# A change to a kernel

A Trainium2 kernel in raw Bass. Each change is traced through the code before it is run; then its result is given, and at the end why.

## The inputs

From the reference program:

~~~python
D_MODEL = 1024
BATCH = 1
SEQ = 256
DEPTH = 2
PLE_DIM = 256
ROPE_THETA = 500000.0
NORM_EPS = 1e-6
Q_BLOCK = 128
DA_HEADS = 4
DA_DQK = 64
DA_DV = 2 * DA_DQK
DA_ROT = DA_DQK // 4
SSD_HEADS = 8
SSD_HEADDIM = 64
SSD_DINNER = SSD_HEADS * SSD_HEADDIM
SSD_GROUPS = 2
SSD_DSTATE = 128
SSD_CONV = 4
SSD_CHUNK = 128
SSD_CONV_DIM = SSD_DINNER + 2 * SSD_GROUPS * SSD_DSTATE
GLA_HEADS = 4
GLA_DK = 64
GLA_DV = 128
GLA_GATE_RANK = 16
GLA_GATE_NORMALIZER = 16.0
GLA_CHUNK = 64
DA_WIDTH = DA_HEADS * DA_DV
GLA_WIDTH = GLA_HEADS * GLA_DV
MIX_WIDTH = DA_WIDTH + SSD_DINNER + GLA_WIDTH
D_FF = -(-8 * D_MODEL // (3 * 256)) * 256
IN_SIZES = (
    DA_HEADS * 2 * DA_DQK,
    DA_HEADS * 2 * DA_DQK,
    DA_WIDTH,
    SSD_DINNER,
    SSD_CONV_DIM,
    SSD_HEADS,
    GLA_HEADS * GLA_DK,
    GLA_HEADS * GLA_DK,
    GLA_WIDTH,
    GLA_WIDTH,
    GLA_GATE_RANK,
)
IN_COLS = sum(IN_SIZES)
IN_SPLITS = tuple(int(v) for v in np.cumsum(IN_SIZES)[:-1])
DEPTH_2 = 4
def setup_inputs(seed=0):
    out = dict(first_inputs(seed))
    for name, value in second_inputs(seed + 1).items():
        if name != "x":
            out[name + "_2"] = value
    return out
def setup_inputs(seed=0):
    import zlib
    import numpy as np
    out = dict(_drawn_inputs(seed))
    spreads = {}
    factors = {'da_q_norm': 5.793,
     'da_k_norm': 5.641,
     'da_lambda_q1': 4.074,
     'da_lambda_k2': 3.647,
     'da_sub_norm': 5.756,
     'ssd_conv_b': 2.928,
     'ssd_norm': 4.26,
     'gla_b_gate': 8.0,
     'gla_norm': 7.303,
     'ffn_norm': 3.312,
     'norm_gain_2': 7.431,
     'moba_qk_gain_2': 8.0,
     'swa_qk_gain_2': 8.0,
     'swa_sinks_2': 200.0}
    for name, (base, spread) in spreads.items():
        noise = np.random.default_rng([zlib.crc32(name.encode()), seed]).standard_normal(out[name].shape)
        drawn = base * np.exp(spread * noise) if base else spread * noise
        out[name] = __import__('jax').numpy.asarray(drawn.astype(out[name].dtype))
    for name, factor in factors.items():
        out[name] = (out[name] * factor).astype(out[name].dtype)
    return out
~~~

## The kernel

This version passes the check below. Parts that the changes do not touch are left out, as marked.

~~~python
import math
from contextlib import ExitStack
import numpy as np
import concourse.bass as bass
from concourse import mybir
F32 = mybir.dt.float32
F32R = mybir.dt.float32r
BF16 = mybir.dt.bfloat16
I32 = mybir.dt.int32
ALU = mybir.AluOpType
ACT = mybir.ActivationFunctionType
AX = mybir.AxisListType.X
P = 128
D = 1024
KT = D // P
S = 256
# ... lines 17 to 19 left out
DEPTH = 2
# ... lines 21 to 28 left out
TWO_PI_PARTS = (6.28125, 0.0019340515136718750, 1.2556659146e-06)
def constants():
    p = np.arange(P)
    q = np.arange(P)
    ident = np.eye(P)
# ... lines 34 to 53 left out
    ang = (np.arange(S, dtype=np.float32)[None, :] * inv2[p % 32][:, None]).astype(np.float32)
    cos2, sin2 = np.cos(ang.astype(np.float64)), np.sin(ang.astype(np.float64))
    inv1 = (np.float32(500000.0) ** (-np.arange(0, 16, 2, dtype=np.float32) / np.float32(16))).astype(np.float32)
    inv = np.where(p % 64 < 16, inv1[p % 8], 0.0)[:, None]
# ... lines 58 to 60 left out
    at, cols = {}, 0
    for name, a in parts.items():
        at[name] = (cols, cols + a.shape[1])
        cols += a.shape[1]
    return np.concatenate([a.astype(np.float32) for a in parts.values()], 1), at
ATT_STEP = dict(v_copied=1, pv_done=1, y_ready=1, scores=2, qk_ready=1, y_high=1)
NORMED = dict(qk_sq=1, qk_ss=1, qk_rs=1, qk_n=1, qk_rot=1, negmax=2, exps=2)
KINDS = {
    "da": dict(ATT_STEP, **NORMED, p_ready=1, p_tr=1, pt_ready=1, y_sq=1, y_ss=1, y_rs=1, y_whole=1),
    "moba": dict(ATT_STEP, **NORMED, p_ready=2, p_tr=2, pt_ready=2),
# ... lines 71 to 77 stand in the diff
ADA_SLOTS = 4
ADA_BLOCK = ADA_SLOTS * P
ADA_BLOCKS = 6 * D // ADA_BLOCK
SLOT_MIX, SLOT_PLE, SLOT_ADA, SLOT_FF, SLOT_SMALL = 0, 2, 4, 8, 11
N_SLOTS = 15
# ... lines 83 to 89 left out
def schedule():
    phases, at = [], {}
    def phase(kind, counts, **more):
        phases.append((kind, dict(at), more))
        for k, v in counts.items():
            at[k] = at.get(k, 0) + v
# ... lines 96 to 115 left out
        counts.update(high2=0, unit_done2=0)
        phase("att", counts, att=kind, n=n, **more)
    def add(**more):
        phase("add", dict(x_ready=4), **more)
    def ffn(ada=None, **more):
        counts = dict(silu_ready=NF, mid=NF, mid_high=NF, mid_ready=NF, up_done=NF, down_done=NF,
                      w_high=3 * NF - 2, **slots(SLOT_FF, [NF - 1, NF - 1, NF]))
        if ada is not None:
            counts.update(ada_sums=ADA_BLOCKS, ada_stored=ADA_BLOCKS, **slots(SLOT_ADA, [ADA_BLOCKS] * ADA_SLOTS))
        start = dict(at)
        phase("ffn", counts, ada=ada, **more)
        return start
# ... lines 128 to 133 stand in the diff
        for g in range(2):
            phase("gla", dict(GLA, **slots(SLOT_MIX, [1] * 8), **slots(SLOT_SMALL + 1, [1])), layer=l, g=g)
        add(gate=None, last=("slot7", 1))
        norm(gain=("ffn", l), split="ffn", layer=l, stack=1)
        ada_at = ffn(ada=l, layer=l, stack=1)
        add(gate=None, last=("down_done", 0))
        phase("ada_units", {}, ada=l, start=ada_at)
        phase("ple", dict(ple_t=1, ple_tc=1, ple_s=KT, ple_d=KT, x_ready=4,
# ... lines 142 to 145 left out
        kind = ("sb", "moba", "swa")[l % 3]
# ... lines 147 to 149 left out
        attention(kind, 8, layer=l)
        if ada_at:
            phase("ada_end", {}, ada=l + 1, start=ada_at)
        add(gate=(l, 2), last=("unit_done3", 0))
# ... lines 154 to 158 left out
        add(gate=(l, 5), last=("down_done", 0))
    phase("store", dict())
    return phases
def two_stacks(nc, a, table_dram, cols, out):
    phases = schedule()
    ctx = ExitStack()
    with ctx:
        ctx.enter_context(nc.allow_non_contiguous_dma(reason="small parameters"))
        def sb(name, shape, dt=F32):
            return ctx.enter_context(nc.sbuf_tensor(name, shape, dt))
        const = sb("const", [P, table_dram.shape[1]])
# ... lines 170 to 176 left out
        pcol = sb("pcol", [P, 4, P])
        ada_bias = pcol[:, 2:4, :]
        lam_in = sb("lam_in", [P, DEPTH, 4, 64])
        lam_tmp = sb("lam_tmp", [P, DEPTH, 2, 64])
        lam = sb("lam", [P, DEPTH, 4])
        neg_lam = sb("neg_lam", [P, DEPTH])
        da_gain = sb("da_gain", [P, DEPTH])
        dt_bias = sb("dt_bias", [P, DEPTH, 8])
        a_neg = sb("a_neg", [P, DEPTH, 8])
        wg2 = sb("wg2", [16, DEPTH, 256])
        sinks = sb("sinks", [P, 16])
        a_log = sb("a_log", [P, DEPTH, 8])
        skip_all = sb("skip_all", [P, DEPTH, 8])
        skip = sb("skip", [P, DEPTH, 4])
        c_act = sb("c_act", [P, KT])
        mod = sb("mod", [P, DEPTH_2, ADA_TILES])
        mod_gain = sb("mod_gain", [P, DEPTH_2, 2, KT])
        pos_i = sb("pos_i", [P, S], I32)
        cos1 = sb("cos1", [P, S])
        sin1 = sb("sin1", [P, S])
        rs = sb("rs", [P, S])
# ... lines 198 to 200 left out
        ang, turns = qk[:, 0:256], qk[:, 256:512]
        ang2 = qkc[:, 0:256]
        ce, xdt = qk, qkc.rearrange("p (t h d) -> p t h d", t=TT, h=4)
        prow = sq2[:, :].rearrange("p (n c) -> p n c", n=4)
# ... lines 205 to 217 left out
        ysq = sb("ysq", [P, 512])
        ada_part, ada_rows = qkc, ysq
        conv, xbc = (x_rows[:, n, :].rearrange("p (j s) -> p j s", j=4) for n in range(2))
        z_sb = sb("z_sb", [P, 2, S])
# ... lines 222 to 242 left out
        acc = ctx.enter_context(nc.psum_tensor("acc", [P, KT, S], F32))
        bank = ctx.enter_context(nc.psum_tensor("bank", [P, 4, 512], F32))
        names = sorted({k for _, at, _ in phases for k in at if not k.startswith(("slot", "extra", "high", "unit_done"))})
        sem = {k: ctx.enter_context(nc.semaphore(k)) for k in names}
        slot_full = [ctx.enter_context(nc.semaphore(f"slot_full{n}")) for n in range(N_SLOTS)]
        slot_used = [ctx.enter_context(nc.semaphore(f"slot_used{n}")) for n in range(N_SLOTS)]
        slot_high = [ctx.enter_context(nc.semaphore(f"slot_high{n}")) for n in range(SLOT_FF)]
        unit_done = [ctx.enter_context(nc.semaphore(f"unit_done{n}")) for n in range(SLOT_FF)]
        loaded = ctx.enter_context(nc.semaphore("loaded"))
# ... lines 252 to 254 left out
        params_turned = ctx.enter_context(nc.semaphore("params_turned"))
        params_ready = ctx.enter_context(nc.semaphore("params_ready"))
        x_turned = ctx.enter_context(nc.semaphore("x_turned"))
        rows_ready = ctx.enter_context(nc.semaphore("rows_ready"))
        small_ready = ctx.enter_context(nc.semaphore("small_ready"))
        small_exp = ctx.enter_context(nc.semaphore("small_exp"))
        cact_ready = ctx.enter_context(nc.semaphore("cact_ready"))
        rope_ready = ctx.enter_context(nc.semaphore("rope_ready"))
        reduced = ctx.enter_context(nc.semaphore("reduced"))
        stored = ctx.enter_context(nc.semaphore("stored"))
        def C(name, lo=0, hi=None):
            b, e = cols[name]
            return const[:, b + lo:(e if hi is None else b + hi)]
        def B(n, lo=0, hi=512):
            return bank[:, n, lo:hi]
# ... lines 270 to 279 left out
        CONV_B, C_ROW, SSD_G = 96, 112, 120
        CONV_W, B_GATE, GLA_G, DA_SUB, DA_Q, DA_K, MOBA_G, SWA_G = 0, 64, 68, 70, 72, 74, 76, 78
# ... lines 282 to 285 left out
        def rows(n, lo, hi):
# ... lines 287 to 292 left out
        loads = [
# ... lines 294 to 322 left out
        def _(sp):
# ... lines 324 to 334 left out
            for kind, at, ph in phases:
# ... lines 336 to 339 left out
                if kind == "att":
# ... lines 341 to 364 left out
                    else:
# ... lines 366 to 374 left out
                        last = ph["n"] - 1
# ... lines 376 to 398 left out
                elif kind == "ffn":
# ... lines 400 to 416 left out
                    with sp.Fori(0, NF // 2 - 1) as i:
                        cols = [sp.snap((2 * i + b) * P + P) for b in range(2)]
                        rows = [sp.snap((2 * i + b) * P) for b in range(2)]
# ... lines 420 to 446 left out
        def _(pe):
            for n in range(N_SLOTS):
                pe.sem_inc(slot_used[n], 1)
            def wk(n, k):
                return wslot[:, n, P * k:P * k + P]
            def feature_tile(n, dst, uses, at=None):
                pe.wait_ge(slot_full[n], uses)
                for k in range(KT):
                    if at is not None:
                        pe.wait_ge(sem["h_ready"], at + k + 1)
                    mm = pe.matmul(dst, wk(n, k), hT[:, k, :], start=(k == 0), stop=(k == KT - 1))
                mm.then_inc(slot_used[n], 1)
                return mm
            def token_tiles(n, dst, uses):
# ... lines 461 to 464 left out
                mm.then_inc(slot_used[n], 1)
# ... lines 466 to 469 left out
            def ada_sum(at, block):
                s = SLOT_ADA + ADA_SLOTS - 1
                pe.wait_ge(slot_used[s], at.get(f"slot{s}", 0) + block + 2)
# ... lines 473 to 478 left out
            def split_tile(n, part, dst, ready, first=None):
                pe.wait_ge(slot_used[n], ready)
# ... lines 481 to 493 left out
            def add_out(n, y, tiles=range(KT), free=True):
                for m in tiles:
                    mm = pe.matmul(acc[:, m, :], wk(n, m), y, start=False, stop=False, skip_group_check=True)
                if free:
                    mm.then_inc(slot_used[n], 1)
            pe.wait_ge(consts_ready, 1)
            pe.wait_ge(x_loaded, 32)
            ident = C("ident")
            for m in range(KT):
                for t in range(TT):
                    mm = pe.transpose(acc[:, m, P * t:P * t + P], x_rows[:, t, P * m:P * m + P], ident)
# ... lines 505 to 511 stand in the diff
                n = ph["n"]
                g = lambda k: at.get(k, 0)
                normed = att != "sb"
# ... lines 515 to 557 left out
                def proj_v(i, t):
                    if t == 0:
                        loads = 32 if att == "swa" else 16
                        pe.wait_ge(slot_full[2], 16 * (g("slot2") + g("extra2")) + loads * (i + 1))
                        if isinstance(i, int):
                            pe.wait_ge(sem["h_ready"], g("h_ready"))
# ... lines 564 to 571 left out
                def out_sums(i):
                    pe.wait_ge(sem["y_sq"], g("y_sq") + i + 1)
                    pe.matmul(B(2, 0, 256), C("ones"), ysq[:, 0:256], start=True, stop=True).then_inc(sem["y_ss"], 1)
                def out(i):
                    pe.wait_ge(slot_used[3], g("slot3") + i + 2)
                    pe.wait_ge(sem["y_ready"], g("y_ready") + i + 1)
                    split_out(PART_DOWN).then_inc(unit_done[3], 1)
                def whole(i, first, prior):
# ... lines 580 to 611 left out
                last = n - 1
# ... lines 613 to 618 left out
            for kind, at, ph in phases:
                g = lambda k: at.get(k, 0)
                full = lambda n: 16 * (g(f"slot{n}") + g(f"extra{n}") + 1)
                if kind == "norm":
                    for k in range(KT):
                        if k % 2 == 0:
                            pe.wait_ge(sem["squares"], g("squares") + k // 2 + 1)
                        mm = pe.matmul(B(0, 0, 256), C("ones"), sqT[:, k, :], start=(k == 0), stop=(k == KT - 1))
                    mm.then_inc(sem["sumsq"], 1)
                    clear_acc()
# ... lines 629 to 636 stand in the diff
                    for t in range(TT):
                        for k in range(KT):
# ... lines 639 to 646 stand in the diff
                    for t in range(TT):
                        for h in range(4):
                            i = 4 * t + h
                            mm = pe.matmul(B(t, P * h, P * h + P), da[:, i:i + 1].broadcast_to([P, P]), C("upto"),
                                           start=True, stop=True)
                    mm.then_inc(sem["ssd_cum"], 1)
                    pe.wait_ge(sem["ssd_act"], g("ssd_act") + 1)
                    for t in range(TT):
                        for j in range(2):
                            mm = pe.transpose(B(2, 256 * t + P * j, 256 * t + P * j + P), xbc[:, j, P * t:P * t + P], ident)
                    mm.then_inc(sem["ssd_xtok"], 1)
                    pe.wait_ge(sem["ssd_cumc"], g("ssd_cumc") + 1)
                    pe.transpose(B(3, 128, 256), xbc[:, 2, 0:P], ident)
                    for t in range(TT):
# ... lines 661 to 666 stand in the diff
                    pe.wait_ge(sem["ssd_m"], g("ssd_m") + 1)
                    pe.wait_ge(sem["ssd_stc"], g("ssd_stc") + 1)
                    for h in range(4):
                        j, r = h // 2, slice(64 * (h % 2), 64 * (h % 2) + 64)
                        for t in range(TT):
                            mm = pe.matmul(bank[r, 2, 256 * j + P * t:256 * j + P * t + P], xdt[:, t, h, :],
                                           mt[:, t, P * h:P * h + P], start=True, stop=(t == 0))
# ... lines 674 to 683 stand in the diff
                        add_out(6 + j, y_sb[:, 256 * j:256 * j + 256])
                elif kind == "gla":
                    gg = ph["g"]
                    pe.wait_ge(slot_full[SLOT_SMALL + 1], full(SLOT_SMALL + 1))
                    for k in range(KT):
# ... lines 689 to 696 stand in the diff
                    for n in range(2):
                        token_tiles(2 + n, lambda t: B(1, 256 * t + P * n, 256 * t + P * n + P), full(2 + n))
                    for n in range(2):
                        feature_tile(4 + n, B(2, 256 * n, 256 * n + 256), full(4 + n))
                    pe.wait_ge(sem["gla_kee"], g("gla_kee") + 1)
                    pe.wait_ge(sem["gla_ev"], g("gla_ev") + 1)
                    for t in range(TT):
                        mm = pe.transpose(B(2, P * t, P * t + P), qkc[:, P * t:P * t + P], ident)
# ... lines 705 to 714 left out
                    for c in range(3):
                        t, r = c // 2, slice(64 * (c % 2), 64 * (c % 2) + 64)
                        for hh in range(2):
                            d = slice(64 * hh, 64 * hh + 64)
                            dst = bank[d, 3, 0:P] if c == 1 else bank[d, 2, 256 + 64 * c:384 + 64 * c]
# ... lines 720 to 735 left out
                    pe.matmul(B(2), C("ones"), ysq[:, :], start=True, stop=True).then_inc(sem["gla_ss"], 1)
                    pe.wait_ge(sem["gla_yn"], g("gla_yn") + 1)
                    for j in range(2):
                        pe.wait_ge(slot_full[6 + j], full(6 + j))
                        add_out(6 + j, y_sb[:, 256 * j:256 * j + 256])
                elif kind == "ffn":
                    ada = ph["ada"]
                    def up(f, b, first=False):
                        for n in range(2):
                            s = SLOT_FF + n
                            pe.wait_ge(slot_used[s], g(f"slot{s}") + f + 1)
# ... lines 747 to 782 left out
                elif kind == "ple":
# ... lines 784 to 791 left out
                    def ple_tile(i, b, reused):
# ... lines 793 to 799 left out
                        mm.then_inc(slot_used[s], 1)
# ... lines 801 to 805 left out
                        mm.then_inc(slot_used[s], 1)
# ... lines 807 to 819 left out
        def _(act):
            act.dma_start(x_rows[:, :, :], a["x"][0].rearrange("(t p) d -> p t d", p=P)).then_inc(x_loaded, 16)
            act.dma_start(const[:, :], table_dram).then_inc(x_loaded, 16)
            for dst, src in loads:
                act.dma_start(dst, src).then_inc(loaded, 16)
            def copy(dst, src):
                return act.activation(dst, src, ACT.Copy)
            def inverse_root(dst, src, n):
                act.activation(dst, src, ACT.Ln, scale=1.0 / n, bias=epst[:, 0:1])
                act.drain()
                return act.activation(dst, dst, ACT.Exp, scale=-0.5)
            def log_one_plus_exp(tmp, src, scale=1.0):
                act.activation(tmp, src, ACT.Abs, scale=scale)
                act.drain()
                act.activation(tmp, tmp, ACT.Exp, scale=-1.0)
                act.drain()
                return act.activation(tmp, tmp, ACT.Ln, bias=1.0)
# ... lines 837 to 851 stand in the diff
                act.wait_ge(slot_full[n], loads)
                copy(w_hi[:, part, :], wslot[:, n, :]).then_inc(slot_high[n], 1)
            def unit_loads(at, att, n, i):
                return 16 * (at.get(f"slot{n}", 0) + at.get(f"extra{n}", 0)) + (32 if att == "swa" and n == 1 else 16) * (i + 1)
            def attention(ph, at):
# ... lines 857 to 860 left out
                def whole(i, prior, more=True):
# ... lines 862 to 867 left out
                    if prior is not None:
                        for hh in range(heads):
                            if att == "sb":
                                act.wait_ge(sem["sb_la"], g("sb_la") + 2 * prior + hh + 1)
                                act.activation(pt[:, hh, :], pr[:, hh, :], ACT.Exp).then_inc(sem["sb_exp"], 1)
# ... lines 873 to 878 left out
                    if prior is not None:
                        act.wait_ge(sem["pv_done"], g("pv_done") + prior + 1)
                        if att == "da":
                            act.activation(ysq[:, 0:256], B(1, 0, 256), ACT.Square).then_inc(sem["y_sq"], 1)
                        else:
                            copy(y_hi[:, 0:256], B(3, 0, 256)).then_inc(sem["y_high"], 1)
                    if i is not None:
                        act.wait_ge(slot_used[2], g("slot2") + i + 2)
                        copy(v_sb[:, :, 0:P], B(1, 256, 512).rearrange("p (t d) -> p t d", t=TT)).then_inc(sem["v_copied"], 1)
                    if prior is not None and att == "da":
                        act.wait_ge(sem["y_ss"], g("y_ss") + prior + 1)
                        inverse_root(rs[:, :], B(2, 0, 256), P).then_inc(sem["y_rs"], 1)
# ... lines 891 to 920 left out
            def high(n, part, loads):
                act.wait_ge(slot_full[n], loads)
                copy(w_hi[:, part, :], wslot[:, n, :]).then_inc(sem["w_high"], 1)
            for kind, at, ph in phases:
                g = lambda k: at.get(k, 0)
                if kind == "norm":
# ... lines 927 to 938 left out
                    inverse_root(rs[:, :], B(0, 0, 256), D).then_inc(sem["rstd"], 1)
                    if ph["split"]:
                        gain = ph["gain"]
                        for k in range(KT):
                            if gain[0] == "two":
                                act.wait_ge(sem["h_scaled"], g("h_scaled") + k + 1)
                                c = 24 * gain[2] + k
                                ins = act.activation(h_hi[:, k, :], sqT[:, k, :], ACT.Identity, bias=mod[:, gain[1], c:c + 1])
                            else:
# ... lines 948 to 953 stand in the diff
                    act.wait_ge(sem["ssd_u"], g("ssd_u") + 1)
                    act.activation(dts[:, 1, :], dts[:, 0, :], ACT.Abs)
                    act.drain()
                    act.activation(dts[:, 2, :], dts[:, 1, :], ACT.Exp, scale=-1.0)
# ... lines 958 to 966 stand in the diff
                    act.activation(dif[:, 0, :], dif[:, 0, :], ACT.Exp).then_inc(sem["ssd_dec"], 1)
# ... lines 968 to 973 stand in the diff
                    inverse_root(rs[:, :], B(3, 0, 256), 256).then_inc(sem["ssd_rs"], 1)
                elif kind == "gla":
                    act.wait_ge(slot_used[SLOT_SMALL + 1], g(f"slot{SLOT_SMALL + 1}") + 2)
# ... lines 977 to 980 left out
                    act.activation(sq2[:, 0:256], rs2[:, 0:256], ACT.Exp, scale=1.0 / 16)
                    act.activation(sq2[:, 256:512], rs2[:, 0:256], ACT.Exp, scale=-1.0 / 16)
                    act.wait_ge(sem["gla_ked"], g("gla_ked") + 1)
                    act.activation(qkn[:, 256:512], rs2[:, 256:512], ACT.Exp, scale=1.0 / 16).then_inc(sem["gla_e"], 1)
                    act.wait_ge(slot_used[3], g("slot3") + 2)
                    copy(v_sb[:, :, :], B(1).rearrange("p (t d) -> p t d", t=TT))
                    act.wait_ge(slot_used[5], g("slot5") + 2)
                    act.activation(silu_g[:, :, :], B(2).rearrange("p (j s) -> p j s", j=2), ACT.Silu).then_inc(sem["gla_ev"], 1)
# ... lines 989 to 994 left out
                elif kind == "ffn":
                    act.preload_act_table(ACT.Silu)
                    def step(f, b, more=True, first=False):
# ... lines 998 to 1002 left out
                        act.activation(silu_g[:, b, :], B(b, 0, 256), ACT.Silu).then_inc(sem["silu_ready"], 1)
# ... lines 1004 to 1015 left out
                elif kind == "ple":
# ... lines 1017 to 1021 left out
                    with act.Fori(0, KT // 2) as i:
                        for b in range(2):
                            s = SLOT_PLE + b
                            act.wait_ge(slot_used[s], g(f"slot{s}") + i + 2)
# ... lines 1026 to 1028 left out
        def _(dve):
            def stt(out, x, scalar, y, op0=ALU.mult, op1=ALU.mult):
                return dve.scalar_tensor_tensor(out=out, in0=x, scalar=scalar, in1=y, op0=op0, op1=op1)
            dve.memset(zero[:, :], 0.0)
            dve.memset(epst[:, :], EPS)
            dve.memset(attm[:, :, :], 0.0).then_inc(consts_ready, 1)
            dve.wait_ge(x_turned, 1)
            for q in range(4):
# ... lines 1037 to 1079 stand in the diff
                   .then_inc(slot_used[n], 1)
            def attention(ph, at):
                att, n, l = ph["att"], ph["n"], ph["layer"]
                g = lambda k: at.get(k, 0)
                mix_low = lambda n, part, i: low_of(n, part, g(f"high{n}") + i + 1)
                if att != "sb":
                    gains = qk_gains(att, l)
                    cos, sin = (cos1[:, :], sin1[:, :]) if att == "da" else (C("cos2"), C("sin2"))
                    mask = C("window") if att == "swa" else C("causal")
                def end_softmax(i):
                    if att == "sb":
# ... lines 1091 to 1094 left out
                        for hh in range(2):
                            dve.wait_ge(sem["sb_exp"], g("sb_exp") + 2 * i + hh + 1)
                            dve.tensor_tensor(pt[:, hh, :], pt[:, hh, :], C("past"), ALU.mult).then_inc(sem["pt_ready"], 1)
# ... lines 1098 to 1106 left out
                    for hh in range(1 if att == "da" else 2):
                        dve.tensor_scalar(pr[:, hh, 0:128], pr[:, hh, 0:128], rinv[:, 2 * hh:2 * hh + 1], None, ALU.mult)
                        last = dve.tensor_scalar(pr[:, hh, 128:384], pr[:, hh, 128:384], rinv[:, 2 * hh + 1:2 * hh + 2],
                                                 None, ALU.mult)
                        if att != "da":
                            last.then_inc(sem["p_ready"], 1)
# ... lines 1113 to 1117 left out
                def out_low(i):
                    dve.wait_ge(sem["y_high"], g("y_high") + i + 1)
                    dve.tensor_tensor(y_lo[:, 0:256], y_sb[:, 0:256] if att == "da" else B(3, 0, 256), y_hi[:, 0:256],
                                      ALU.subtract).then_inc(sem["y_ready"], 1)
                def end_da(i):
                    dve.wait_ge(sem["y_rs"], g("y_rs") + i + 1)
                    stt(y_sb[:, 0:256], B(1, 0, 256), da_gain[:, l:l + 1], rs[:, :]).then_inc(sem["y_whole"], 1)
                def whole(i, prior, more=True):
# ... lines 1126 to 1128 left out
                    if i is not None and att != "sb":
                        dve.wait_ge(sem["qk_rs"], g("qk_rs") + i + 1)
                        stt(qkn[:, 0:256], B(0, 0, 256), gains[0], rs2[:, 0:256])
                        stt(qkn[:, 256:512], B(0, 256, 512), gains[1], rs2[:, 256:512]).then_inc(sem["qk_n"], 1)
# ... lines 1133 to 1192 left out
            def ada_unit(at, ada, i, n, waits):
                s = SLOT_ADA + n
                for j in range(2):
# ... lines 1196 to 1200 left out
                    if k == 0:
                        last = dve.tensor_scalar(ada_part[:, :], w, c, None, ALU.mult)
                    else:
                        if k == KT - 1 and waits:
                            ada_store(at, ada, i - 1)
                        last = stt((ada_rows if k == KT - 1 else ada_part)[:, :], w, c, ada_part[:, :], ALU.mult, ALU.add)
                last.then_inc(slot_used[s], 1)
# ... lines 1208 to 1213 left out
            def low(n, part, count):
                dve.wait_ge(sem["w_high"], count)
                dve.tensor_tensor(w_lo[:, part, :], wslot[:, n, :], w_hi[:, part, :], ALU.subtract).then_inc(slot_used[n], 1)
            for kind, at, ph in phases:
                g = lambda k: at.get(k, 0)
                if kind == "norm":
# ... lines 1220 to 1227 left out
                    dve.wait_ge(sem["rstd"], g("rstd") + 1)
                    shifted = gain[0] == "two"
                    shift = lambda k: mod[:, gain[1], 24 * gain[2] + k:24 * gain[2] + k + 1]
                    def h_low(k):
# ... lines 1232 to 1234 left out
                        else:
                            ins = dve.tensor_tensor(h_lo[:, k, :], hT[:, k, :], h_hi[:, k, :], ALU.subtract)
                        ins.then_inc(sem["h_parts"], 1)
                    for k in range(KT + 2):
                        if k < KT:
                            stt((sqT if shifted else hT)[:, k, :], xT[:, k, :], w[:, k:k + 1], rs[:, :])\
                                .then_inc(sem["h_scaled" if shifted else "h_ready"], 1)
                        if k >= 2:
                            h_low(k - 2)
# ... lines 1244 to 1249 stand in the diff
                    l, gr = ph["layer"], ph["g"]
                    tile_of = (2 * gr, 2 * gr + 1, 4 + gr, 6 + gr)
                    wcol = lambda w, j: pcol[:, 1, 32 * l + 8 * w + tile_of[j]:32 * l + 8 * w + tile_of[j] + 1]
                    for half in range(2):
                        dve.wait_ge(slot_used[1 + 2 * half], g(f"slot{1 + 2 * half}") + 2)
                        for w in range(3, -1, -1):
                            for j in (2 * half, 2 * half + 1):
                                src = B(half, 256 * (j % 2), 256 * (j % 2) + 256)
                                if w == 3:
                                    cb = CONV_B + 8 * l + tile_of[j]
                                    last = dve.tensor_scalar(conv[:, j, :], src, wcol(3, j), pcol[:, 0, cb:cb + 1], ALU.mult, ALU.add)
                                else:
                                    lag = 3 - w
                                    last = stt(conv[:, j, lag:S], src[:, 0:S - lag], wcol(w, j), conv[:, j, lag:S], ALU.mult, ALU.add)
                            if w:
                                dve.drain()
                    last.then_inc(sem["ssd_conv"], 1)
                    u, ab, e, ln, m, dt, lost, da = (dts[:, n, :] for n in range(8))
                    dve.wait_ge(slot_used[SLOT_SMALL], g(f"slot{SLOT_SMALL}") + 2)
                    halves4 = lambda ap: ap.rearrange("p (t h) -> p t h", t=TT)
                    dve.tensor_tensor(halves4(u), halves4(B(3, 0, 8)), per_tile(dt_bias[:, l, 4 * gr:4 * gr + 4], 2), ALU.add)\
                       .then_inc(sem["ssd_u"], 1)
                    dve.drain()
                    dve.tensor_scalar(m, u, 0.0, None, ALU.max)
                    dve.wait_ge(sem["ssd_ln"], g("ssd_ln") + 1)
# ... lines 1275 to 1284 left out
                    dve.tensor_tensor(halves4(da), halves4(dt), per_tile(a_neg[:, l, 4 * gr:4 * gr + 4], 2), ALU.mult)\
                       .then_inc(sem["ssd_da"], 1)
                    dve.wait_ge(sem["ssd_cum"], g("ssd_cum") + 1)
                    dve.tensor_copy(cum[:, :], B(3, 16, 24)).then_inc(sem["ssd_cumc"], 1)
# ... lines 1289 to 1291 left out
                    for t in range(TT):
                        for h in range(4):
                            last = dve.tensor_scalar(dif[:, t, P * h:P * h + P], B(t, P * h, P * h + P),
                                                     cum[:, 4 * t + h:4 * t + h + 1], 0.0, ALU.subtract, ALU.min)
                        last.then_inc(sem["ssd_dif"], 1)
                    dve.wait_ge(sem["ssd_xtok"], g("ssd_xtok") + 1)
# ... lines 1298 to 1303 left out
                    dve.wait_ge(sem["ssd_cb"], g("ssd_cb") + 1)
                    dve.tensor_copy(b_tok[:, :], B(3, 128, 256))
                    dve.tensor_tensor(cbm[:, :, :], B(3, 256, 512).rearrange("p (t s) -> p t s", t=TT),
                                      per_tile(C("upto"), TT), ALU.mult).then_inc(sem["ssd_xe"], 1)
# ... lines 1308 to 1312 left out
                    dve.tensor_tensor(four(ce[:, :]), four(ce[:, :]), per_tile(xbc[:, 3, P:S], 4), ALU.mult)\
                       .then_inc(sem["ssd_m"], 1)
                    dve.wait_ge(sem["ssd_st"], g("ssd_st") + 1)
                    dve.tensor_copy(prev[:, :], B(3, 256, 512)).then_inc(sem["ssd_stc"], 1)
                    dve.wait_ge(sem["ssd_y"], g("ssd_y") + 1)
                    for j in range(2):
                        c = 2 * gr + j
# ... lines 1320 to 1325 stand in the diff
                    for j in range(2):
                        c = SSD_G + 4 * l + 2 * gr + j
                        y = y_sb[:, 256 * j:256 * j + 256]
                        last = stt(y, y, pcol[:, 0, c:c + 1], rs[:, :])
                    last.then_inc(sem["ssd_yn"], 1)
                elif kind == "gla":
# ... lines 1332 to 1335 left out
                    dve.tensor_scalar(u, B(3, 256, 512), pcol[:, 1, c:c + 1], None, ALU.add).then_inc(sem["gla_u"], 1)
# ... lines 1337 to 1342 left out
                    dve.tensor_tensor_scan(bc, C("keep"), ls, 0.0, ALU.mult, ALU.add).then_inc(sem["gla_scan"], 1)
                    dve.drain()
                    chunks = lambda ap: ap.rearrange("p (c s) -> p c s", c=4)
                    dve.tensor_tensor(chunks(rs2[:, 256:512]), chunks(bc)[:, :, 63:64].broadcast_to([P, 4, 64]), chunks(bc),
                                      ALU.subtract).then_inc(sem["gla_ked"], 1)
                    dve.wait_ge(sem["gla_e"], g("gla_e") + 1)
                    dve.wait_ge(slot_used[1], g("slot1") + 2)
# ... lines 1350 to 1355 left out
                    for r in (0, 64):
                        view = lambda ap: ap[r:r + 64].rearrange("p h (t s) -> p h t s", t=TT)[:, :, :, r:r + 64]
                        tri = C("tri64")[r:r + 64].unsqueeze(1).unsqueeze(1).broadcast_to([64, 2, TT, 64])
                        last = dve.tensor_tensor(view(attm[:, :, :]), view(bank[:, 0:2, 0:256]), tri, ALU.mult)
                    last.then_inc(sem["gla_attm"], 1)
# ... lines 1361 to 1372 left out
                elif kind == "add":
                    last, freed = ph["last"]
                    done = slot_used[int(last[4:])] if last[:4] == "slot" else \
                        unit_done[int(last[9:])] if last[:4] == "unit" else sem[last]
                    dve.wait_ge(done, g(last) + freed)
                    for q in range(4):
                        if ph["gate"] is None:
                            last = dve.tensor_tensor(xT[:, 2 * q:2 * q + 2, :], xT[:, 2 * q:2 * q + 2, :],
                                                     acc[:, 2 * q:2 * q + 2, :], ALU.add)
                        else:
                            l, part = ph["gate"]
                            for m in (2 * q, 2 * q + 1):
                                last = stt(xT[:, m, :], acc[:, m, :], mod[:, l, 8 * part + m:8 * part + m + 1], xT[:, m, :],
# ... lines 1386 to 1433 left out
                elif kind == "store":
                    dve.wait_ge(x_turned, 2)
                    for t in range(TT):
                        last = dve.tensor_copy(x_rows[:, t, :], acc[:, 4 * t:4 * t + 4, :].rearrange("p m s -> p (m s)"))
# ... lines 1438 to 1443 left out
def kernel(**inputs):
# ... lines 1445 to 1454 left out
    table, cols = constants()
    table_dram = nc.inline_tensor(table, "table").ap()
# ... lines 1457 to 1460 left out
~~~

## The check

Each version is built for the chip and then run in the instruction-level simulator with its race detector on. The run must end, and the outputs must be finite and agree with the reference within bounds. A version can fail by a data race, a semaphore race, a deadlock, NaN or inf, wrong values, a read of memory that it has not written, or a refusal by the build. The simulator fills memory that was never written with NaN and refuses most reads of bytes that still belong to an earlier tile.

## Change 1, to the kernel above

~~~diff
--- before.py
+++ after.py
@@ -71,7 +71,7 @@
     "swa": dict(ATT_STEP, **NORMED, p_ready=2, p_tr=2, pt_ready=2),
     "sb": dict(ATT_STEP, s_read=2, sb_log=2, sb_spm=2, sb_later=2, sb_la=2, sb_exp=2, pt_ready=2),
 }
-SSD = dict.fromkeys("""ssd_conv ssd_u ssd_ln ssd_da ssd_act ssd_cum ssd_cumc ssd_xtok ssd_cb ssd_xe ssd_st
+SSD = dict.fromkeys("""ssd_z ssd_conv ssd_u ssd_ln ssd_da ssd_act ssd_cum ssd_cumc ssd_xtok ssd_cb ssd_xe ssd_st
                        ssd_m ssd_stc ssd_y ssd_yg ssd_sq ssd_ss ssd_rs ssd_yn""".split(), 1) | dict(ssd_dif=2, ssd_dec=2)
 GLA = dict.fromkeys("""gla_lr gla_pgk gla_u gla_ls gla_scan gla_ked gla_e gla_ev gla_dec gla_kee gla_tr gla_kt gla_att
                        gla_attm gla_states gla_st gla_o gla_sq gla_ss gla_rs gla_yn""".split(), 1)
@@ -128,6 +128,8 @@
     phase("setup", dict(x_ready=4))
     for l in range(DEPTH):
         norm(gain=("attn", l), split="att", att="da")
+        if l == 0:
+            phase("setup_2", {})
         attention("da", 4, layer=l)
         for g in range(2):
             phase("ssd", dict(SSD, **slots(SLOT_MIX, [1] * 8), **slots(SLOT_SMALL, [1])), layer=l, g=g)
@@ -505,7 +507,7 @@
             mm.then_inc(x_turned, 1)
             pe.wait_ge(loaded, 16 * len(loads))
             for n, rows in enumerate((P, N_B, 96, 96)):
-                mm = pe.transpose(B(0, P * n, P * n + rows), prow[0:rows, n, :], const[0:rows, cols["ident"][0]:cols["ident"][0] + rows])
+                mm = pe.transpose(B(2, P * n, P * n + rows), prow[0:rows, n, :], const[0:rows, cols["ident"][0]:cols["ident"][0] + rows])
             mm.then_inc(params_turned, 1)
             def attention(ph, at, first_h):
                 att = ph["att"]
@@ -629,8 +631,9 @@
                 elif kind == "att":
                     attention(ph, at, True)
                 elif kind == "ssd":
-                    for n in range(2):
-                        mm = feature_tile(n, B(0, 256 * n, 256 * n + 256), full(n))
+                    if ph["g"] == 0:
+                        for n in range(2):
+                            feature_tile(n, B(0, 256 * n, 256 * n + 256), full(n))
                     for n in range(2):
                         feature_tile(2 + n, B(1, 256 * n, 256 * n + 256), full(2 + n))
                     pe.wait_ge(slot_full[SLOT_SMALL], full(SLOT_SMALL))
@@ -639,8 +642,6 @@
                             mm = pe.matmul(B(3, 4 * t, 4 * t + 4), hT[:, k, P * t:P * t + P], wsmall[:, 0, 4 * k:4 * k + 4],
                                            start=(k == 0), stop=(k == KT - 1))
                     mm.then_inc(slot_used[SLOT_SMALL], 1)
-                    for n in range(2):
-                        feature_tile(4 + n, B(2, 256 * n, 256 * n + 256), full(4 + n))
                     pe.wait_ge(sem["ssd_da"], g("ssd_da") + 1)
                     da = dts[:, 7, :]
                     pe.matmul(B(3, 16, 24), C("upto"), da, start=True, stop=True)
@@ -661,6 +662,9 @@
                         mm = pe.matmul(B(3, 256 + P * t, 384 + P * t), xbc[:, 2, P * t:P * t + P], xbc[:, 3, P * t:P * t + P],
                                        start=True, stop=True)
                     mm.then_inc(sem["ssd_cb"], 1)
+                    pe.wait_ge(sem["ssd_dif"], g("ssd_dif") + 1)
+                    for n in range(2):
+                        feature_tile(4 + n, B(0, 256 * n, 256 * n + 256), full(4 + n))
                     pe.wait_ge(sem["ssd_xe"], g("ssd_xe") + 1)
                     pe.matmul(B(3, 256, 512), b_tok[:, :], xe[:, :, :].rearrange("p h d -> p (h d)"), start=True, stop=True)\
                         .then_inc(sem["ssd_st"], 1)
@@ -674,10 +678,13 @@
                         mm = pe.matmul(bank[r, 2, 256 * j + P:256 * j + 256], prev[:, 64 * h:64 * h + 64],
                                        ce[:, P * h:P * h + P], start=False, stop=True)
                     mm.then_inc(sem["ssd_y"], 1)
+                    pe.wait_ge(sem["ssd_z"], g("ssd_z") + 1)
+                    feature_tile(0, B(0, 0, 256), full(0) + 16)
                     pe.wait_ge(sem["ssd_sq"], g("ssd_sq") + 1)
                     for j in range(2):
                         mm = pe.matmul(B(3, 0, 256), C("ones"), ysq[:, 256 * j:256 * j + 256], start=(j == 0), stop=(j == 1))
                     mm.then_inc(sem["ssd_ss"], 1)
+                    feature_tile(1, B(0, 256, 512), full(1) + 16)
                     pe.wait_ge(sem["ssd_yn"], g("ssd_yn") + 1)
                     for j in range(2):
                         pe.wait_ge(slot_full[6 + j], full(6 + j))
@@ -689,8 +696,9 @@
                         mm = pe.matmul(bank[0:16, 3, 0:256], wsmall[:, 1, 16 * k:16 * k + 16], hT[:, k, :],
                                        start=(k == 0), stop=(k == KT - 1))
                     mm.then_inc(slot_used[SLOT_SMALL + 1], 1)
-                    for n in range(2):
-                        feature_tile(n, B(0, 256 * n, 256 * n + 256), full(n))
+                    if gg == 1:
+                        for n in range(2):
+                            feature_tile(n, B(0, 256 * n, 256 * n + 256), full(n))
                     pe.wait_ge(sem["gla_lr"], g("gla_lr") + 1)
                     pe.matmul(B(3, 256, 512), wg2[0:16, ph["layer"], P * gg:P * gg + P], qkc[0:16, 0:256],
                               start=True, stop=True).then_inc(sem["gla_pgk"], 1)
@@ -837,15 +845,6 @@
             def load_p(l):
                 act.dma_start(p_rows[:, :, :], a["p"][l, 0].rearrange("(t p) d -> p t d", p=P)).then_inc(p_loaded, 16)
             LN_EXP = "natural_log_exp_and_others"
-            act.preload_act_table_set(LN_EXP)
-            act.wait_ge(small_ready, 1)
-            act.activation(lam[:, :, 2:4], lam[:, :, 0:2], ACT.Exp)
-            act.activation(a_neg[:, :, :], a_log[:, :, :], ACT.Exp).then_inc(small_exp, 1)
-            act.wait_ge(rope_ready, 1)
-            act.activation(sin1[:, :], turns[:, :], ACT.Sin)
-            act.activation(cos1[:, :], ang2[:, :], ACT.Sin).then_inc(rope_ready, 1)
-            act.wait_ge(params_ready, 1)
-            act.activation(c_act[:, :], pcol[:, 0, C_ROW:SSD_G], ACT.Silu).then_inc(cact_ready, 1)
             act.wait_ge(x_turned, 1)
             load_p(0)
             def mix_high(n, part, loads):
@@ -948,6 +947,16 @@
                                 act.wait_ge(sem["h_ready"], g("h_ready") + k + 1)
                                 ins = copy(h_hi[:, k, :], hT[:, k, :])
                             ins.then_inc(sem["h_high"], 1)
+                elif kind == "setup_2":
+                    act.wait_ge(small_ready, 1)
+                    act.activation(lam[:, :, 2:4], lam[:, :, 0:2], ACT.Exp)
+                    act.activation(a_neg[:, :, :], a_log[:, :, :], ACT.Exp).then_inc(small_exp, 1)
+                    act.wait_ge(rope_ready, 1)
+                    act.activation(sin1[:, :], turns[:, :], ACT.Sin)
+                    act.activation(cos1[:, :], ang2[:, :], ACT.Sin).then_inc(rope_ready, 1)
+                    act.wait_ge(params_ready, 1)
+                    act.activation(c_act[:, :], pcol[:, 0, C_ROW:SSD_G], ACT.Silu).then_inc(cact_ready, 1)
+                    act.preload_act_table_set(LN_EXP)
                 elif kind == "att":
                     attention(ph, at)
                 elif kind == "ssd":
@@ -958,9 +967,7 @@
                     act.drain()
                     act.activation(dts[:, 3, :], dts[:, 2, :], ACT.Ln, bias=1.0).then_inc(sem["ssd_ln"], 1)
                     act.wait_ge(sem["ssd_conv"], g("ssd_conv") + 1)
-                    act.activation(xbc[:, :, :], conv[:, :, :], ACT.Silu)
-                    act.wait_ge(slot_used[5], g("slot5") + 2)
-                    act.activation(z_sb[:, :, :], B(2).rearrange("p (j s) -> p j s", j=2), ACT.Silu).then_inc(sem["ssd_act"], 1)
+                    act.activation(xbc[:, :, :], conv[:, :, :], ACT.Silu).then_inc(sem["ssd_act"], 1)
                     act.preload_act_table_set(LN_EXP)
                     act.wait_ge(sem["ssd_dif"], g("ssd_dif") + 1)
                     act.activation(wexp[:, :], wend[:, :], ACT.Exp)
@@ -968,6 +975,10 @@
                     act.wait_ge(sem["ssd_dif"], g("ssd_dif") + 2)
                     act.activation(dif[:, 1, :], dif[:, 1, :], ACT.Exp)
                     act.activation(ce[:, :], B(1), ACT.Exp).then_inc(sem["ssd_dec"], 1)
+                    act.preload_act_table(ACT.Silu)
+                    act.wait_ge(slot_used[5], g("slot5") + 2)
+                    act.activation(z_sb[:, :, :], B(0).rearrange("p (j s) -> p j s", j=2), ACT.Silu).then_inc(sem["ssd_z"], 1)
+                    act.preload_act_table_set(LN_EXP)
                     act.wait_ge(sem["ssd_yg"], g("ssd_yg") + 1)
                     act.activation(ysq[:, :], y_sb[:, :], ACT.Square).then_inc(sem["ssd_sq"], 1)
                     act.wait_ge(sem["ssd_ss"], g("ssd_ss") + 1)
@@ -1037,43 +1048,9 @@
                 dve.tensor_copy(xT[:, 2 * q:2 * q + 2, :], acc[:, 2 * q:2 * q + 2, :]).then_inc(sem["x_ready"], 1)
             dve.wait_ge(params_turned, 1)
             for n, r in enumerate((P, N_B, 96, 96)):
-                last = dve.tensor_copy(pcol[:, n, 0:r], B(0, P * n, P * n + r))
+                last = dve.tensor_copy(pcol[:, n, 0:r], B(2, P * n, P * n + r))
             last.then_inc(params_ready, 1)
-            dve.wait_ge(loaded, 16 * len(loads))
-            dve.tensor_tensor(lam_tmp[:, :, :, :], lam_in[:, :, 0::2, :], lam_in[:, :, 1::2, :], ALU.mult)
             dve.drain()
-            dve.tensor_reduce(lam[:, :, 0:2], lam_tmp[:, :, :, :], AX, ALU.add).then_inc(small_ready, 1)
-            dve.wait_ge(small_exp, 1)
-            for l in range(DEPTH):
-                init = 0.8 - 0.6 * math.exp(-0.3 * l)
-                stt(neg_lam[:, l:l + 1], lam[:, l, 3:4], init, lam[:, l, 2:3], ALU.subtract, ALU.subtract)
-                dve.tensor_scalar(da_gain[:, l:l + 1], pcol[:, 1, DA_SUB + l:DA_SUB + l + 1], 1.0 - init, None, ALU.mult)
-            dve.tensor_scalar(a_neg[:, :, :], a_neg[:, :, :], -1.0, None, ALU.mult)
-            for half in range(2):
-                r = slice(64 * half, 64 * half + 64)
-                dve.tensor_copy(skip[r, :, :], skip_all[r, :, half::2])
-            dve.tensor_copy(ang[:, :], pos_i[:, :])
-            dve.drain()
-            dve.tensor_scalar(ang[:, :], ang[:, :], C("inv"), None, ALU.mult)
-            dve.drain()
-            for quarter, dst in ((0.0, turns), (0.25, ang2)):
-                whole = rs
-                dve.tensor_scalar(whole[:, :], ang[:, :], 0.5 / math.pi, quarter, ALU.mult, ALU.add)
-                dve.drain()
-                dve.tensor_scalar(whole[:, :], whole[:, :], 12582912.0, None, ALU.add)
-                dve.drain()
-                dve.tensor_scalar(whole[:, :], whole[:, :], -12582912.0, None, ALU.add)
-                dve.drain()
-                stt(dst[:, :], whole[:, :], -TWO_PI_PARTS[0], ang[:, :], ALU.mult, ALU.add)
-                for part in TWO_PI_PARTS[1:]:
-                    dve.drain()
-                    stt(dst[:, :], whole[:, :], -part, dst[:, :], ALU.mult, ALU.add)
-                dve.drain()
-                dve.tensor_scalar(dst[:, :], dst[:, :], 2 * math.pi * quarter, 3.1415925, ALU.add, ALU.min)
-                dve.drain()
-                last = dve.tensor_scalar(dst[:, :], dst[:, :], -3.1415925, None, ALU.max)
-            last.then_inc(rope_ready, 1)
-            dve.wait_ge(rope_ready, 2)
             def low_of(n, part, count):
                 dve.wait_ge(slot_high[n], count)
                 dve.tensor_tensor(w_lo[:, part, :], wslot[:, n, :], w_hi[:, part, :], ALU.subtract)\
@@ -1244,6 +1221,42 @@
                     if shifted and ph["split"] == "att":
                         for k in range(KT):
                             dve.tensor_scalar(hT[:, k, :], sqT[:, k, :], shift(k), None, ALU.add).then_inc(sem["h_ready"], 1)
+                elif kind == "setup_2":
+                    dve.wait_ge(loaded, 16 * len(loads))
+                    dve.tensor_tensor(lam_tmp[:, :, :, :], lam_in[:, :, 0::2, :], lam_in[:, :, 1::2, :], ALU.mult)
+                    dve.drain()
+                    dve.tensor_reduce(lam[:, :, 0:2], lam_tmp[:, :, :, :], AX, ALU.add).then_inc(small_ready, 1)
+                    dve.wait_ge(small_exp, 1)
+                    for l in range(DEPTH):
+                        init = 0.8 - 0.6 * math.exp(-0.3 * l)
+                        stt(neg_lam[:, l:l + 1], lam[:, l, 3:4], init, lam[:, l, 2:3], ALU.subtract, ALU.subtract)
+                        dve.tensor_scalar(da_gain[:, l:l + 1], pcol[:, 1, DA_SUB + l:DA_SUB + l + 1], 1.0 - init, None, ALU.mult)
+                    dve.tensor_scalar(a_neg[:, :, :], a_neg[:, :, :], -1.0, None, ALU.mult)
+                    for half in range(2):
+                        r = slice(64 * half, 64 * half + 64)
+                        dve.tensor_copy(skip[r, :, :], skip_all[r, :, half::2])
+                    dve.tensor_copy(ang[:, :], pos_i[:, :])
+                    dve.drain()
+                    dve.tensor_scalar(ang[:, :], ang[:, :], C("inv"), None, ALU.mult)
+                    dve.drain()
+                    for quarter, dst in ((0.0, turns), (0.25, ang2)):
+                        whole = ysq[:, 0:256]
+                        dve.tensor_scalar(whole, ang[:, :], 0.5 / math.pi, quarter, ALU.mult, ALU.add)
+                        dve.drain()
+                        dve.tensor_scalar(whole, whole, 12582912.0, None, ALU.add)
+                        dve.drain()
+                        dve.tensor_scalar(whole, whole, -12582912.0, None, ALU.add)
+                        dve.drain()
+                        stt(dst[:, :], whole, -TWO_PI_PARTS[0], ang[:, :], ALU.mult, ALU.add)
+                        for part in TWO_PI_PARTS[1:]:
+                            dve.drain()
+                            stt(dst[:, :], whole, -part, dst[:, :], ALU.mult, ALU.add)
+                        dve.drain()
+                        dve.tensor_scalar(dst[:, :], dst[:, :], 2 * math.pi * quarter, 3.1415925, ALU.add, ALU.min)
+                        dve.drain()
+                        last = dve.tensor_scalar(dst[:, :], dst[:, :], -3.1415925, None, ALU.max)
+                    last.then_inc(rope_ready, 1)
+                    dve.wait_ge(rope_ready, 2)
                 elif kind == "att":
                     attention(ph, at)
                 elif kind == "ssd":
@@ -1320,6 +1333,7 @@
                         stt(y_sb[:, 256 * j:256 * j + 256], xbc[:, j, :], skip[:, l, c:c + 1], B(2, 256 * j, 256 * j + 256),
                             ALU.mult, ALU.add)
                     dve.drain()
+                    dve.wait_ge(sem["ssd_z"], g("ssd_z") + 1)
                     dve.tensor_tensor(y_sb[:, :], y_sb[:, :], z_sb[:, :, :].rearrange("p j s -> p (j s)"), ALU.mult)\
                        .then_inc(sem["ssd_yg"], 1)
                     dve.wait_ge(sem["ssd_rs"], g("ssd_rs") + 1)
~~~

### Trace

1. The hunks, in order.
 - `SSD` gains `ssd_z`, one per ssd phase.
 - `schedule` adds `setup_2` after the first norm, with no counts.
 - PE's parameter transposes move from bank 0 to bank 2.
 - PE ssd: tiles 0 and 1 (bank 0) are issued only for `g == 0`; tiles 4 and 5 leave bank 2 for bank 0, after `ssd_dif`; next-phase tiles 0 and 1 go to bank 0 after `ssd_z`.
 - PE gla issues tiles 0 and 1 only for `gg == 1`.
 - ACT's start-up work moves into `setup_2`. Its ssd z `Silu` reads bank 0 and increments `ssd_z`.
 - DVE reads parameters from bank 2. Lambda and rope work moves to `setup_2`, with scratch `ysq[:, 0:256]` in place of `rs`. It waits on `ssd_z` before the gate multiply.

2. Semaphore creation. `names` is taken from the `at` snapshots. The second ssd phase's snapshot contains `ssd_z` = 1, so `sem["ssd_z"]` exists. Phase waits are `g("ssd_z") + 1` = 1, 2, 3, 4 over the four ssd phases, with one increment each from ACT.

3. `setup_2` in the other engines. PE's `if kind ==` chain shows no branch for it, and the shown SP branches name other kinds, so both skip it. ACT and DVE both carry one.

4. Does the early norm lack something the removed start-up gave it? ACT's norm uses `epst`, which DVE wrote before the memset that increments `consts_ready`. PE waits `consts_ready` before the transposes that raise `x_turned`, and ACT still waits `x_turned`, so the order is carried through. DVE's gain `w` comes from `pcol`, written earlier on DVE, and the remaining `dve.drain()` stands between. `rs` is no longer rope scratch, so ACT's `inverse_root(rs...)` meets no DVE scratch write.

5. Does bank 0 in the norm collide with the parameter copies? The copies now read `B(2, P * n, ...)`, while the norm sums use `B(0, 0, 256)`. They are different banks. Attention's later writes to bank 2 come after `h_ready`, which DVE increments only after its `pcol` copies. No overlap remains.

6. Can `setup_2` deadlock? DVE finishes the norm (needing `rstd` and `h_high`, both from ACT's norm), then increments `small_ready`. ACT then does `Exp`, raising `small_exp` to 1; DVE continues to `rope_ready` = 1; ACT computes `sin1` and `cos1`, making 2; DVE passes `wait_ge(rope_ready, 2)`. `params_ready` was raised long before. There is no circular wait.

7. Scratch in `setup_2`. `ang` and `turns` are in `qk`, `ang2` is in `qkc`, and `whole` is in `ysq`. The norm's printed lines use `sqT`, `hT`, `rs`, `h_hi` and `h_lo`. ACT's attention follows its own `setup_2`, therefore follows `rope_ready` = 1, after which DVE touches none of the scratch until `rope_ready` = 2. Each dependent DVE step of the rope code is separated by `dve.drain()`, as before the move. `neg_lam`, `da_gain`, `cos1` and `sin1` are ready before DVE's attention, and `a_neg` and `skip` before ssd. `load_p(0)` is now issued earlier, still after `x_turned`; the placement of `p_rows` is left out.

8. SSD `g == 0`, bank 0. Tiles 0 and 1 fill it. DVE's conv reads it before `ssd_da`, for which PE waits before the `cum` broadcasts overwrite banks 0 and 1. DVE then reads `B(0, P * h, ...)` for four h and increments `ssd_dif` on the last. PE's `wait_ge(sem["ssd_dif"], g("ssd_dif") + 1)` precedes tiles 4 and 5. Does ACT still read bank 0's broadcast? Its printed reads are `dif`, `wend` and `B(1)` for `ce`; none is in bank 0. Bank 1's remaining reads are in another bank, so no collision arises.

9. Could that wait stall PE against DVE? DVE's dif loop follows `ssd_cumc` and precedes its wait on `ssd_xtok`. PE has issued `ssd_cum`, `ssd_xtok` and `ssd_cb` by then, and the printed lines up to dif need nothing later from PE. ACT waits `slot_used[5]` at `g + 2`, where the initial increment supplies 1 and tile 5 the other. Progress is assured.

10. Bank 2 in ssd. Its first use is now the `ssd_xtok` transposes after `ssd_act`. ACT's `ssd_act` follows its previous-phase work, and `ssd_da` follows DVE's previous reads of bank 2. Dropping z from bank 2 therefore exposes no reader.

11. z. ACT writes `z_sb` from `B(0)` and raises `ssd_z`; DVE waits for it before multiplying. The previous phase's DVE read of `z_sb` precedes `ssd_yg`, which ACT awaited, so the rewrite is ordered. PE's next tile 0 also waits `ssd_z`, so ACT has finished with bank 0. ACT changes table sets around the `Silu`; the Trainium skill's ScalarE page says a compiler pass places a load before each activation needing one, so numbers do not hinge on the preloads.

12. Prefetched tiles. Say slot 0 and its extras have had N loads when ssd `g == 0` starts. `full(0)` = 16(N+1), the prefetch waits 16(N+2), and ssd `g == 1` would have waited 16(N+2). They match, and the prefetch in `g == 1` waits 16(N+3), which is gla `gg == 0`'s value. Gla `gg == 1` then issues its own. Thus each slot has one `slot_used` increment per phase, as `slots(SLOT_MIX, [1] * 8)` counts. Layer 1 repeats this.

13. Could SP fail to provide the prefetched load? Slot 0 is freed by its own tile in the current phase, or by the preceding prefetch, long before the need. Only slots 6 and 7 stay held to phase end; a deadlock would need SP to queue their next loads ahead of 0 and 1. SP's ssd loop is left out, and no printed line suggests that order.

14. Does bank 0 survive until it is read? Between the prefetch and conv of `g == 1`, PE writes banks 1 and 3; before gla's read, banks 3, 1 and 2. The second prefetched tile's `start` clears written-bits over the bank, not data (the Trainium skill, PSUM page), and tile 0 is complete. Conv waits `slot_used[1]` at `g + 2`, and gla's reader waits the same. `hT` holds through ssd and gla, since only a norm is shown rewriting it.

15. Operands remain legal: matmuls to PSUM from SBUF, ACT reading one bank of 512 columns, DVE on SBUF scratch. No buffer is added.

16. The riskiest new access is the reuse of bank 0 for z and then for the next phase's tiles. The `ssd_dif` wait and the `ssd_z` waits close it. The left-out SP order and the `p_rows` placement are the residual doubts. The forecast is a pass.

Verdict before the run: it passes the check (chance of passing: 86 in 100).

### Result

The version passed the check.

## Why change 1 passed

A near version failed with a data race:

~~~text
RaceCondition: Single-core race (core 0)
READ(pcol) without proper synchronization with prior op WRITE(pcol) which is DVE instruction #8, but this READ is only synchronized with DVE instructions through #7.
Prior Instruction I-9096 : DVE TensorCopy wait:S[params_turned]>=1 out=[dt.float32@pcol_set:[[512, 128], [1, 128]]] in=[dt.float32@bank_set+1024:[[2048, 128], [1, 128]]] 
[cut]
~~~

From that version to this one:

~~~diff
--- before.py
+++ after.py
@@ -1051,4 +1051,5 @@
                 last = dve.tensor_copy(pcol[:, n, 0:r], B(2, P * n, P * n + r))
             last.then_inc(params_ready, 1)
+            dve.drain()
             def low_of(n, part, count):
                 dve.wait_ge(slot_high[n], count)
~~~

The easiest place to break is the order between DVE's four `pcol` copies and DVE's own later reads of `pcol`. The change removes the start-up block behind those copies but leaves its `dve.drain()` standing right after `last.then_inc(params_ready, 1)`. In the kernel before the change the same line protected these reads, then behind the `lam_tmp` product.

The near version lacks only that line. Its message names the first copy: `in` is `bank_set+1024`, and 2 × 512 = 1024 is `B(2, 0, 128)`. Counted from 1, three memsets and four `xT` copies make seven, so this copy is DVE instruction #8. The reader is ordered only through #7, the last `xT` copy; that fits the `x_ready` path into the first norm and back through `rstd`.

The reader is cut from the message. Likely it is the norm's `stt(...)` with the gain `w[:, k:k + 1]`; the line that sets `w` is left out. ACT's read waits on `params_ready`, so it is not the likely one.

With a DVE reader, the message and the one-line repair give the deciding rule: DVE issue order alone does not order a read after a write. The Trainium skill's VectorE page agrees that a same-engine read-after-write is not safe by itself, though its stale reads were measured only with no instruction between. The near version on a chip: not run.

The trace in hindsight. The forecast was right. Step 4 decided it: "the remaining `dve.drain()` stands between" is the line whose absence gave the near version its race. Step 16 nevertheless ranked bank 0 as the riskiest access.

Step 12 is false in "each slot has one `slot_used` increment per phase". Slots 0 and 1 get 2, 1, 0 and 1 over the two ssd and two gla phases. The total of four does agree with the schedule, and the printed waits are still met.

Steps 5, 6 and 9 lean partly on left-out attention, norm and ssd lines. The pass settles in the simulator the doubts about SP's load order and the placement of `p_rows`, which steps 7, 13 and 16 left open.

To carry over. When a start-up block is moved later, list the drains and waits inside it and check which of them also ordered writes that stay behind, such as copies that the same engine reads later as per-partition operands.
